# A change to a kernel

A Trainium2 kernel in raw Bass for eight cores. Each change is traced through the code before it is run; then its result is given, and at the end why.

## The inputs

From the reference program:

~~~python
D_MODEL = 4096
BATCH = 2
SEQ = 4096
DEPTH = 1
N_BRANCHES = 2
POOL_WIDTH = D_MODEL // 2
CONV_WIDTH = D_MODEL // 2
POOL_WINDOWS = (2, 4, 8, 16)
N_POOL_GROUPS = len(POOL_WINDOWS)
POOL_GROUP_DIM = POOL_WIDTH // N_POOL_GROUPS
CONV_K = 3
NORM_EPS = 1e-6
SPLIT_SIZES = (POOL_WIDTH, POOL_WIDTH, CONV_WIDTH, CONV_WIDTH, CONV_WIDTH, CONV_WIDTH,
               N_BRANCHES * D_MODEL)
PROJ_WIDTH = sum(SPLIT_SIZES)
SPLIT_POINTS = tuple(int(v) for v in np.cumsum(SPLIT_SIZES)[:-1])
def setup_inputs(seed: int = 0) -> dict:
    key = jax.random.key(seed)
    ks = jax.random.split(key, 11)
    d = D_MODEL
    x = jax.random.normal(ks[0], (BATCH, SEQ, d), jnp.float32)
    norm_w = 1.0 + 0.02 * jax.random.normal(ks[1], (DEPTH, d), jnp.float32)
    w_in = jax.random.normal(ks[2], (DEPTH, d, PROJ_WIDTH), jnp.float32) * d ** -0.5
    pool_w = jax.random.normal(ks[3], (DEPTH, N_POOL_GROUPS, POOL_GROUP_DIM, POOL_GROUP_DIM), jnp.float32) * POOL_GROUP_DIM ** -0.5
    pool_scale = 1.0 + 0.1 * jax.random.normal(ks[4], (DEPTH, POOL_WIDTH), jnp.float32)
    conv_w = jax.random.normal(ks[5], (DEPTH, CONV_K, CONV_WIDTH), jnp.float32) * CONV_K ** -0.5
    conv_b = 0.02 * jax.random.normal(ks[6], (DEPTH, CONV_WIDTH), jnp.float32)
    gate_b = 0.02 * jax.random.normal(ks[7], (DEPTH, N_BRANCHES, d), jnp.float32)
    w_branch = jax.random.normal(ks[8], (DEPTH, N_BRANCHES, POOL_WIDTH, d), jnp.float32) * POOL_WIDTH ** -0.5
    w_out = jax.random.normal(ks[9], (DEPTH, d, d), jnp.float32) * d ** -0.5
    final_norm_w = 1.0 + 0.02 * jax.random.normal(ks[10], (d,), jnp.float32)
    return {"x": x, "norm_w": norm_w, "w_in": w_in, "pool_w": pool_w,
            "pool_scale": pool_scale, "conv_w": conv_w, "conv_b": conv_b,
            "gate_b": gate_b, "w_branch": w_branch, "w_out": w_out,
            "final_norm_w": final_norm_w}
~~~

## The kernel

This version passes the check below. Parts that the changes do not touch are left out, as marked.

~~~python
import contextlib
import numpy as np
import concourse.bass as bass
import concourse.mybir as mybir
from concourse.bass_utils import run_bass_kernel_spmd
F32 = mybir.dt.float32
BF16 = mybir.dt.bfloat16
AF = mybir.ActivationFunctionType
ALU = mybir.AluOpType
NCORES = 8
D = 4096
TH = 512
T = 2 * TH
HALO = 16
TU = HALO + T
EPS = 1e-6
WINDOWS = (2, 4, 8, 16)
PC_NORMW = 0
PC_PSCALE = 32
PC_CW0 = 48
PC_CW1 = 64
PC_CW2 = 80
PC_CB = 96
PC_GB0 = 112
PC_GB1 = 144
PC_FNW = 176
NPRM = 208
M3, M1, M5, M7, M4, M6, M2 = range(7)
NT = 7
FIRST = 2
GROUPS = []
# ... lines 32 to 34 left out
        GROUPS += [("uc", _p), ("cc", _p), ("bc", _p), ("zc", _p)]
GROUPS += [("gt", _n) for _n in range(FIRST + 4, 29)] + [("gl", _n) for _n in (29, 30, 31)] + [("gh", _n) for _n in (29, 30, 31)]
NA = len(GROUPS)
GATES = [(_n % 2, _n // 2) for _n in range(32)]
BRANCHES = ([(0, 0), (0, 1), (1, 0), (1, 1)] + [(_n % 2, _n // 2) for _n in range(4, 28)]
            + [(0, 14), (0, 15), (1, 14), (1, 15)])
GROUPS += [("br", _n) for _n in range(32)]
NB = len(GROUPS)
GROUPS += [("wl", _n) for _n in range(3)] + [("wh", _n) for _n in range(3)] + [("wo", _n) for _n in range(3, 16)]
NG = len(GROUPS)
HALF_KINDS = ("gl", "gh", "br", "wl", "wh")
PLACE, TURN, BEFORE = [], [], []
# ... lines 47 to 57 left out
HALO_KINDS = ("up", "uc", "cc")
HALOS_BEFORE = [0]
for _k, _i in GROUPS:
    HALOS_BEFORE.append(HALOS_BEFORE[-1] + (_k in HALO_KINDS))
LEVELS_BEFORE = [0]
for _n in range(8):
    LEVELS_BEFORE.append(LEVELS_BEFORE[-1] + 2 * (_n // 2 + 1))
WIN_PAIRS = [g for g in GROUPS[:NA] if g[0] not in ("gl", "gh")] + [("gt", _n) for _n in (29, 30, 31)]
WIN_INDEX = {g: n for n, g in enumerate(WIN_PAIRS)}
WSLOT = 2048
RAW = {"22": 0, "21": 1, "12": 2, "11": 3}
RAW_ORDER = ("22", "21", "12", "11")
def has_halo(g):
    return GROUPS[g][0] in HALO_KINDS
def build_program():
    nc = bass.Bass("TRN2", target_bir_lowering=False)
    x_d = nc.dram_tensor("x", [16, 128, 4 * TH], F32, kind="ExternalInput").ap()
    xh_d = nc.dram_tensor("xh", [128, 32 * HALO], F32, kind="ExternalInput").ap()
    prm_d = nc.dram_tensor("prm", [128, NPRM], F32, kind="ExternalInput").ap()
    pos_d = nc.dram_tensor("pos", [128, 16], F32, kind="ExternalInput").ap()
    win_d = nc.dram_tensor("win", [len(WIN_PAIRS), 4, 128, 2048], F32, kind="ExternalInput").ap()
    pw_d = nc.dram_tensor("pw", [4, 128, 2048], F32, kind="ExternalInput").ap()
    wf_d = nc.dram_tensor("wf", [8, 128, 2048], F32, kind="ExternalInput").ap()
    wbr_d = nc.dram_tensor("wbr", [32, 4, 128, 1024], F32, kind="ExternalInput").ap()
    wo_d = nc.dram_tensor("wo", [16, 4, 128, 2048], F32, kind="ExternalInput").ap()
    out_d = nc.dram_tensor("outT", [16, 128, 4 * TH], F32, kind="ExternalOutput").ap()
    ys_d = nc.dram_tensor("ys_hold", [NT, 128, 16 * TH], BF16).ap()
    gate_d = nc.dram_tensor("gate_hold", [32, 128, 4 * TH], F32).ap()
    mg_d = nc.dram_tensor("mg_hold", [NT, 128, 16 * TH], BF16).ap()
    xn_d = nc.dram_tensor("xn_hold", [16, 128, 4 * TH], F32).ap()
    es = contextlib.ExitStack()
    with es:
        def sbuf(name, cols, dt):
            return es.enter_context(nc.sbuf_tensor(name, [128, cols], dt))
        AREA = 16 * NT * TH // 2
        WCOLS = 2 * TU
        BIG = sbuf("BIG", AREA + 2 * WCOLS, F32)
        WR = sbuf("WR", 11 * WSLOT, BF16)
        SV = sbuf("SV", 7 * TH, F32)
        PL = sbuf("PL", 8 * TH, BF16)
        STG = sbuf("STG", NT * TH, BF16)
        PW = sbuf("PW", 2048, BF16)
# ... lines 100 to 105 left out
        ps = [es.enter_context(nc.psum_tensor(f"ps{i}", [128, 512], F32)) for i in range(8)]
        def semaphore(name):
            return es.enter_context(nc.semaphore(name))
        def semaphores(names):
            return [semaphore(n) for n in names.split()]
        pe_prod, pe_h21, pe_h12, pe_halo, pe_mix, pe_hsum, pe_sums, pe_first, pe_fsum = semaphores(
            "pe_prod pe_h21 pe_h12 pe_halo pe_mix pe_hsum pe_sums pe_first pe_fsum")
        s3_copied, s1_copied, s4_copied, ha_copied, hb_copied = semaphores(
            "s3_copied s1_copied s4_copied ha_copied hb_copied")
        zp_silu, zc_silu, y_scaled, gate_sig, x_squared, xh_squared, hrs_root, rs_root, h_copied, first_sig = semaphores(
            "zp_silu zc_silu y_scaled gate_sig x_squared xh_squared hrs_root rs_root h_copied first_sig")
        xn_squared, frs_root = semaphores("xn_squared frs_root")
        t3_made, t1_made, t7_made, t4_made, t6_made = semaphores("t3_made t1_made t7_made t4_made t6_made")
        c12_made, d2_made, c11_made, c21_made, d1_made, c22_made = semaphores(
            "c12_made d2_made c11_made c21_made d1_made c22_made")
        ones_set, inv_min, inv_set, acc_made, hacc_made, mean_made, rs_made = semaphores(
            "ones_set inv_min inv_set acc_made hacc_made mean_made rs_made")
        hmean_made, hrs_made, h_raw, h_sums, hh_made = semaphores("hmean_made hrs_made h_raw h_sums hh_made")
        lvl_made, pl_made, t16_made, pl_fixed, pool_y, pool_tiles = semaphores(
            "lvl_made pl_made t16_made pl_fixed pool_y pool_tiles")
        cv_made, y_tap1, y_tap0, y_gated, conv_y, conv_tiles = semaphores(
            "cv_made y_tap1 y_tap0 y_gated conv_y conv_tiles")
        gh_made, xl_made, g_mul, m_raw, m_tiles = semaphores("gh_made xl_made g_mul m_raw m_tiles")
        xn_made, facc_made, fmean_made, frs_made, fin_made = semaphores("xn_made facc_made fmean_made frs_made fin_made")
        w_in = [semaphore(f"w{i}") for i in range(16)]
        pw_in, prm_in, pos_in, xh_in = semaphores("pw_in prm_in pos_in xh_in")
        x_in = [semaphore(f"x{i}") for i in range(16)]
        ys_out, mg_out, first_out = semaphores("ys_out mg_out first_out")
        gate_out = [semaphore(f"go{i}") for i in range(3)]
        gate_in = [semaphore(f"gi{i}") for i in range(4)]
        lo_in = [semaphore(f"lo{i}") for i in range(NT)]
        hi_in = [semaphore(f"hi{i}") for i in range(NT)]
        xr_in = [semaphore(f"xr{i}") for i in range(3)]
        xn_out = [semaphore(f"xo{i}") for i in range(3)]
        out_done = semaphore("out_done")
        block = es.enter_context(nc.Block())
        BIGb = BIG[:, :].bitcast(BF16)
        TILES = BIGb[:, 0:16 * NT * TH].rearrange("q (p t c) -> q p t c", p=16, t=NT)
        WA = BIG[:, AREA:AREA + WCOLS]
        WB = BIG[:, AREA + WCOLS:AREA + 2 * WCOLS]
        PLf = PL[:, :].bitcast(F32)
# ... lines 147 to 152 left out
        D2 = SV[:, 6 * TH:7 * TH]
        def tile(p, t):
            return BIGb[:, (p * NT + t) * TH:(p * NT + t + 1) * TH]
        def stg(t):
            return STG[:, t * TH:(t + 1) * TH]
        def raw(g, which, cols):
            at = (4 * (PLACE[g] // 2) + RAW[which]) * WSLOT + PLACE[g] % 2 * 1024
            return WR[:, at:at + cols]
        def shared(i, cols):
            return WR[:, (8 + i) * WSLOT:(8 + i) * WSLOT + cols]
        def wcols(g):
            return 1024 if GROUPS[g][0] in HALF_KINDS else 2048
        def weights(g, m):
            n = wcols(g)
            return {M3: shared(0, n), M1: shared(1, n), M4: shared(2, n), M5: raw(g, "22", n), M7: raw(g, "21", n),
                    M6: raw(g, "12", n), M2: raw(g, "11", n)}[m]
        def bank(g, name):
            return ps[4 * (g % 2) + "ABCD".index(name)]
        def halo_bank(g):
            return bank(g + 1, "B")
        def pcol(c):
            return prm[:, c:c + 1]
        def chunk(area, ch):
            return area[:, ch * T:(ch + 1) * T]
        def quadrant(area, th, ch):
            return area[:, ch * T + th * TH:ch * T + (th + 1) * TH]
        def padded(area, ch):
            return area[:, ch * TU:(ch + 1) * TU]
        def gate_area(n):
            return PLf if n < FIRST + 4 or n == 31 else WA if n % 2 == 0 else WB
        def gate_store(n):
            return (0, n - FIRST) if n < FIRST + 4 else (0, 4) if n == 31 else (1 + n % 2, (n - FIRST - 4) // 2)
        SHARED3 = WR[:, 8 * WSLOT:11 * WSLOT].rearrange("q (i c) -> q i c", i=3)[:, :, 1024:2048].bitcast(F32)
        PIECES = [WR[:, (8 + i) * WSLOT + 1024:(9 + i) * WSLOT].bitcast(F32) for i in range(3)] + [PWf[:, 512:1024]]
        GATE_BUF = [None, WB, WA, PLf]
        def gate_quadrant(n, th, ch):
            if n % 4 == 0:
                return PIECES[2 * ch + th]
            return quadrant(GATE_BUF[n % 4], th, ch)
        def gate_loaded(n):
            return (32 if n % 4 == 0 else 16) * (n // 4 + 1)
        XR = [WA, WB, PLf]
        def dest(g, th, ch):
            kind, n = GROUPS[g]
            if kind in ("up", "uc"):
                return padded(WA, ch)[:, HALO + th * TH:HALO + (th + 1) * TH]
            if kind in ("zp", "cc"):
                return quadrant(WB, th, ch)
            if kind in ("bc", "zc"):
                return quadrant(WA, th, ch)
            if kind in ("gt", "gl"):
                return quadrant(gate_area(n), th, ch)
            return {(0, 0): D2, (0, 1): S3[g % 2], (1, 0): S4[g % 2], (1, 1): S1[g % 2]}[th, ch]
        def pool_chunk(n, ch):
            return 4 * (n // 2) + n % 2 + 2 * ch
        def tensor_program(t):
            def bank_free(g, name):
                if g < 2:
                    t.wait_ge(first_sig, FIRST_OUT.index(4 * g + "ABCD".index(name)) + 1)
                    return
                t.wait_ge({"A": c22_made, "B": d2_made, "C": c11_made, "D": c21_made}[name], g - 1)
                kind, n = GROUPS[g - 2]
                if kind == "zp":
                    t.wait_ge(pool_y, 4 * (n + 1))
            def activations(g, m):
                kind, n = GROUPS[g]
                if g == 0:
                    t.wait_ge(h_sums, 16 * 5)
                    t.wait_ge(h_copied, 16 * 2)
                elif kind == "br":
                    t.wait_ge((lo_in if BRANCHES[n][0] == 0 else hi_in)[m], 16)
                elif kind == "wl":
                    t.wait_ge(lo_in[m], 32)
                elif kind == "wh":
                    t.wait_ge(hi_in[m], 32)
            def operand(g, m, k):
                kind, n = GROUPS[g]
                upper = kind in ("gh", "wh") or kind == "br" and BRANCHES[n][0] == 1
                return tile(8 * upper + k, m)
            def product(g, m, name, fresh, halo=None):
                K = wcols(g) // 128
                w = weights(g, m)
                activations(g, m)
                ins = None
                for k in range(K):
                    if GROUPS[g][0] == "wh" and k == K - 1 and m == M3:
                        t.wait_ge(m_tiles, 16)
                    if halo is not None:
                        which, ch, first, made = halo
# ... lines 242 to 247 left out
                    ins = t.matmul(bank(g, name)[:, 0:TH], w[:, k * 128:(k + 1) * 128], operand(g, m, k),
                                   start=fresh and k == 0, stop=k == K - 1, skip_group_check=not fresh)
                ins.then_inc(pe_prod, 1)
            def loaded(g, which):
                t.wait_ge(w_in[4 * PLACE[g] + RAW[which]], 16 * TURN[g])
# ... lines 253 to 330 left out
        SQ = [PLf[:, 0:T], PLf[:, T:2 * T]]
        XP = [BIG[:, p * 4 * TH:(p + 1) * 4 * TH] for p in range(16)]
        ACC = SV[:, 0:T]
        RSA = SV[:, 2 * TH:4 * TH]
        RSB = SV[:, 4 * TH:6 * TH]
        HX = STGf[:, 2 * TH:3 * TH]
        HSQ = STGf[:, 0:TH]
        HRS = D2[:, 0:64]
        HRAW = [PL[:, 0:4 * TH], PL[:, 4 * TH:8 * TH]]
        FIRST_OUT = [0, 5, 2, 1, 3, 4, 6, 7]
        FIRST_SEM = [0, 1, 2, 3, 8, 9, 10, 11]
        FACC = [STGf[:, 0:TH], STGf[:, TH:2 * TH]]
        FSQ = STGf[:, 2 * TH:3 * TH]
        FRS = STGf[:, 0:T]
        FROOT = SV[:, 0:T]
        def scalar_program(a):
# ... lines 347 to 364 left out
            for p in range(16):
                a.wait_ge(h_raw, 2 * (p + 1))
                a.activation(out=tile(p, M3), in_=HRAW[p % 2][:, 0:TH], func=AF.Copy).then_inc(h_copied, 1)
                a.activation(out=tile(p, M4), in_=HRAW[p % 2][:, 3 * TH:4 * TH], func=AF.Copy).then_inc(h_copied, 1)
            a.wait_ge(h_copied, 16 * 2)
            a.wait_ge(h_sums, 16 * 5)
            a.wait_ge(pe_first, 16)
            for b in FIRST_OUT:
                n, ch, th = b // 4, b // 2 % 2, b % 2
                br, m = GATES[n]
                a.activation(out=quadrant((PLf, WB)[n], th, ch), in_=ps[b][:, 0:TH], func=AF.Sigmoid,
                             bias=pcol((PC_GB0, PC_GB1)[br] + m + 16 * ch)).then_inc(first_sig, 1)
            def copies_free(g):
                if g < 2:
# ... lines 379 to 382 left out
                if kind == "gh":
                    a.wait_ge(gh_made, 4 * (n - 28))
                elif kind == "br":
                    a.wait_ge(g_mul, 4 * (n + 1))
                elif kind == "wl":
                    a.wait_ge(xl_made, 4 * (n + 1))
                elif kind in ("wh", "wo"):
                    a.wait_ge(xn_made, 4 * (n + 1))
                else:
                    a.wait_ge(c22_made, g - 1)
            def functions(g):
                kind, n = GROUPS[g]
                if kind == "zp":
                    a.wait_ge(c22_made, g + 1)
                    for ch in range(2):
                        a.activation(out=chunk(WB, ch), in_=chunk(WB, ch), func=AF.Silu).then_inc(zp_silu, 1)
                elif kind == "cc":
                    a.wait_ge(cv_made, 6 * (n + 1))
# ... lines 401 to 404 left out
                elif kind == "zc":
                    a.wait_ge(c22_made, g + 1)
                    for ch in range(2):
                        a.activation(out=chunk(WA, ch), in_=chunk(WA, ch), func=AF.Silu).then_inc(zc_silu, 1)
                elif kind in ("gt", "gh"):
                    br, m = GATES[n]
                    if kind == "gt":
                        a.wait_ge(c22_made, g + 1)
                    else:
                        a.wait_ge(gh_made, 4 * (n - 28))
                    for ch in range(2):
                        area = chunk(gate_area(n), ch)
                        a.activation(out=area, in_=area, func=AF.Sigmoid,
                                     bias=pcol((PC_GB0, PC_GB1)[br] + m + 16 * ch)).then_inc(gate_sig, 1)
                elif kind in ("wh", "wo"):
                    for i in range(4):
# ... lines 421 to 430 left out
            for g in range(NG):
# ... lines 432 to 440 left out
                if has_halo(g):
# ... lines 442 to 452 left out
                    for ch, copied in ((0, ha_copied), (1, hb_copied)):
                        to = hc[:, ch * HALO:(ch + 1) * HALO] if kind == "cc" else padded(WA, ch)[:, 0:HALO]
                        a.activation(out=to, in_=halo_bank(g)[:, ch * HALO:(ch + 1) * HALO],
                                     func=AF.Copy).then_inc(copied, 1)
                a.wait_ge(pe_prod, NT * g + M4 + 1)
                a.activation(out=S4[i], in_=bank(g, "D")[:, 0:TH], func=AF.Copy).then_inc(s4_copied, 1)
            functions(NG - 1)
            a.wait_ge(fmean_made, 2)
            a.activation(out=FROOT, in_=FRS, func=AF.Sqrt).then_inc(frs_root, 1)
        def vector_program(v):
            def add(out, in0, in1):
                return v.tensor_tensor(out=out, in0=in0, in1=in1, op=ALU.add)
            def sub(out, in0, in1):
                return v.tensor_tensor(out=out, in0=in0, in1=in1, op=ALU.subtract)
            def mul(out, in0, in1):
                return v.tensor_tensor(out=out, in0=in0, in1=in1, op=ALU.mult)
            def loaded(g, which):
                v.wait_ge(w_in[4 * PLACE[g] + RAW[which]], 16 * TURN[g])
            def sums_first(g):
                n = wcols(g)
                if GROUPS[g] == ("wo", 3):
                    v.wait_ge(m_raw, 64)
                loaded(g, "22")
                loaded(g, "12")
                if g:
                    v.wait_ge(pe_prod, NT * (g - 1) + M3 + 1)
                sub(shared(0, n), raw(g, "12", n), raw(g, "22", n)).then_inc(t3_made, 1)
                loaded(g, "11")
                if g:
                    v.wait_ge(pe_prod, NT * (g - 1) + M1 + 1)
                add(shared(1, n), raw(g, "11", n), raw(g, "22", n)).then_inc(t1_made, 1)
            def sum_t4(g):
                n = wcols(g)
                loaded(g, "21")
                if g:
                    v.wait_ge(pe_prod, NT * (g - 1) + M4 + 1)
                sub(shared(2, n), raw(g, "21", n), raw(g, "11", n)).then_inc(t4_made, 1)
            def sum_t7(g):
                n = wcols(g)
                if has_halo(g):
                    v.wait_ge(pe_h21, HALOS_BEFORE[g] + 1)
                add(raw(g, "21", n), raw(g, "21", n), raw(g, "22", n)).then_inc(t7_made, 1)
            def sum_t6(g):
                n = wcols(g)
                if has_halo(g):
                    v.wait_ge(pe_h12, HALOS_BEFORE[g] + 1)
                add(raw(g, "12", n), raw(g, "11", n), raw(g, "12", n)).then_inc(t6_made, 1)
            def area_free(g):
                kind, n = GROUPS[g]
                if kind == "up" and n == 0:
                    v.wait_ge(h_raw, 32)
                elif kind == "up" and n % 2 or kind == "zp" and n % 2 == 0 or kind == "uc" and n % 2 == 0:
                    v.wait_ge(pl_fixed, 2 * (n if kind == "up" else n + 2))
                elif kind == "up" or kind in ("uc", "cc") and n % 2:
                    v.wait_ge(conv_y, 4 * n)
                elif kind == "zp":
                    v.wait_ge(pool_y, 4 * n)
                elif kind == "cc":
                    v.wait_ge(pool_y, 4 * (n + 2))
                elif kind == "bc":
                    v.wait_ge(y_tap0, 2 * (n + 1))
                elif kind == "zc":
                    v.wait_ge(y_gated, 2 * (n + 1))
                elif kind in ("gt", "gl"):
                    buf, before = gate_store(n)
                    if before:
                        v.wait_ge(gate_out[buf], 16 * before)
                    elif n >= FIRST + 4:
                        v.wait_ge(conv_y, 32)
                elif kind == "gh" and n > 29:
                    v.wait_ge(gh_made, 4 * (n - 29))
                elif kind == "br" and n == 0:
                    v.wait_ge(gh_made, 12)
                elif kind == "br":
                    v.wait_ge(g_mul, 4 * n)
                elif kind == "wl" and n == 0:
                    v.wait_ge(g_mul, 4 * 32)
                elif kind == "wl":
                    v.wait_ge(xl_made, 4 * n)
                elif kind == "wh" and n == 0:
                    v.wait_ge(xl_made, 12)
                elif kind in ("wh", "wo"):
                    v.wait_ge(xn_made, 4 * n)
            def c12(g):
                area_free(g)
                v.wait_ge(s3_copied, g + 1)
                v.wait_ge(pe_prod, NT * g + M5 + 1)
                add(dest(g, 0, 1), bank(g, "B")[:, 0:TH], S3[g % 2]).then_inc(c12_made, 1)
            def c11(g):
                v.wait_ge(s4_copied, g + 1)
                v.tensor_tensor(out=D2, in0=S4[g % 2], in1=bank(g, "B")[:, 0:TH], op=ALU.subtract).then_inc(d2_made, 1)
                v.wait_ge(pe_prod, NT * g + M7 + 1)
                v.wait_ge(d2_made, g + 1)
                add(dest(g, 0, 0), bank(g, "C")[:, 0:TH], D2).then_inc(c11_made, 1)
            def c21_c22(g):
                v.wait_ge(pe_prod, NT * g + M2 + 1)
                v.wait_ge(s1_copied, g + 1)
                v.tensor_tensor(out=S1[g % 2], in0=S1[g % 2], in1=bank(g, "D")[:, 0:TH],
                                op=ALU.subtract).then_inc(d1_made, 1)
                add(dest(g, 1, 0), bank(g, "D")[:, 0:TH], S4[g % 2]).then_inc(c21_made, 1)
                v.wait_ge(d1_made, g + 1)
                add(dest(g, 1, 1), bank(g, "A")[:, 0:TH], S1[g % 2]).then_inc(c22_made, 1)
            def tiles_of(dst, made):
                add(dst(M1), dst(M3), dst(M4))
                add(dst(M5), dst(M3), dst(M7))
                add(dst(M2), dst(M6), dst(M4))
                sub(dst(M7), dst(M7), dst(M4))
                sub(dst(M6), dst(M6), dst(M3)).then_inc(made, 1)
            RAW_TILE = {(0, 0): M3, (0, 1): M7, (1, 0): M6, (1, 1): M4}
            def up_pool(g, n):
                G = n // 2
# ... lines 564 to 573 left out
                for ch in range(2):
                    if n or ch:
                        v.wait_ge(pl_fixed, 2 * n + ch)
                    U = padded(WA, ch)
# ... lines 578 to 595 left out
            def stg_free(n):
                if n:
                    v.wait_ge(ys_out, 16 * n)
            def zp_y(n):
                stg_free(4 * (n // 2) + n % 2)
                v.wait_ge(zp_silu, 2 * (n + 1))
                for i in range(4):
                    ch, th = i // 2, i % 2
                    v.wait_ge(pe_mix, 4 * n + i + 1)
                    v.scalar_tensor_tensor(out=stg(RAW_TILE[th, ch]), in0=bank(GROUPS.index(("zp", n)), "BCDA"[i])[:, 0:TH],
                                           scalar=pcol(PC_PSCALE + pool_chunk(n, ch)), in1=quadrant(WB, th, ch),
                                           op0=ALU.mult, op1=ALU.mult).then_inc(pool_y, 1)
            def zp_tiles(n):
                v.wait_ge(pool_y, 4 * (n + 1))
                tiles_of(stg, pool_tiles)
            def cc_v(g, n):
                v.wait_ge(c22_made, g + 1)
                for ch in range(2):
                    for th in range(2):
                        V = padded(WA, ch)[:, HALO + th * TH:HALO + (th + 1) * TH]
                        mul(V, V, quadrant(WB, th, ch)).then_inc(cv_made, 1)
                    v.wait_ge((ha_copied, hb_copied)[ch], HALOS_BEFORE[g] + 1)
                    Vh = padded(WA, ch)[:, 0:HALO]
                    mul(Vh, Vh, hc[:, ch * HALO:(ch + 1) * HALO]).then_inc(cv_made, 1)
            def cc_taps(n):
                for tap, col, made in ((1, PC_CW1, y_tap1), (2, PC_CW0, y_tap0)):
                    for ch in range(2):
                        c = n + 8 * ch
                        if tap == 1:
                            v.wait_ge(y_scaled, 2 * n + ch + 1)
                            v.wait_ge(cv_made, 6 * (n + 1))
                        else:
                            v.wait_ge(y_tap1, 2 * n + ch + 1)
                        v.scalar_tensor_tensor(out=chunk(WB, ch), in0=padded(WA, ch)[:, HALO - tap:TU - tap],
                                               scalar=pcol(col + c), in1=chunk(WB, ch), op0=ALU.mult,
                                               op1=ALU.add).then_inc(made, 1)
            def bc_gate(g, n):
                v.wait_ge(c22_made, g + 1)
                v.wait_ge(y_tap0, 2 * (n + 1))
                for ch in range(2):
                    mul(chunk(WB, ch), chunk(WB, ch), chunk(WA, ch)).then_inc(y_gated, 1)
            def zc_y(n):
                stg_free(4 * (n // 2) + 2 + n % 2)
                v.wait_ge(y_gated, 2 * (n + 1))
                for ch in range(2):
                    v.wait_ge(zc_silu, 2 * n + ch + 1)
                    for th in range(2):
                        mul(stg(RAW_TILE[th, ch]), quadrant(WB, th, ch), quadrant(WA, th, ch)).then_inc(conv_y, 1)
            def zc_tiles(n):
                v.wait_ge(conv_y, 4 * (n + 1))
                tiles_of(stg, conv_tiles)
            def gate_add(g, n):
                v.wait_ge(c22_made, g + 1)
                for th in range(2):
                    for ch in range(2):
                        q = quadrant(gate_area(n), th, ch)
                        add(q, q, dest(g, th, ch)).then_inc(gh_made, 1)
            def br_gate(g, n):
                br, m = BRANCHES[n]
                v.wait_ge(gate_in[n % 4], gate_loaded(n))
                v.wait_ge(c22_made, g + 1)
                for th in range(2):
                    for ch in range(2):
                        q = gate_quadrant(n, th, ch)
                        mul(q, q, dest(g, th, ch)).then_inc(g_mul, 1)
                if br == 0:
                    return
                n0 = BRANCHES.index((0, m))
                dst = stg
                if m == 15:
                    v.wait_ge(pe_prod, NT * NB)
                    def dst(t):
                        return tile(15, t)
                if m == 0:
                    v.wait_ge(ys_out, 16 * 16)
                elif m < 15:
                    v.wait_ge(mg_out, 16 * m)
                v.wait_ge(g_mul, 4 * (n + 1))
                for th in range(2):
                    for ch in range(2):
                        add(dst(RAW_TILE[th, ch]), gate_quadrant(n0, th, ch), gate_quadrant(n, th, ch)).then_inc(m_raw, 1)
                v.wait_ge(m_raw, 4 * (m + 1))
                tiles_of(dst, m_tiles)
            def wo_add(g, n):
                v.wait_ge(xr_in[n % 3], 16 * (n // 3 + 1))
                v.wait_ge(c22_made, g + 1)
                for ch in range(2):
                    for th in range(2):
                        q = quadrant(XR[n % 3], th, ch)
                        add(q, q, dest(g, th, ch)).then_inc(xl_made if GROUPS[g][0] == "wl" else xn_made, 1)
            def wo_squares(n):
                for i in range(4):
                    ch, th = i // 2, i % 2
                    k = 4 * n + i
                    v.wait_ge(xn_squared, k + 1)
                    if k < 2:
                        v.sem_inc(facc_made, 1)
                        continue
                    v.wait_ge(facc_made, k)
                    add(FACC[th], FACC[th], FSQ).then_inc(facc_made, 1)
            def first_use(g):
                kind, n = GROUPS[g]
# ... lines 698 to 709 left out
                    br_gate(g, n)
                elif kind == "gh":
                    gate_add(g, n)
                elif kind in ("wl", "wh", "wo"):
                    wo_add(g, n)
            def second_use(g):
                kind, n = GROUPS[g]
                if kind == "zp":
                    zp_tiles(n)
                elif kind == "zc":
                    zc_tiles(n)
                elif kind in ("wh", "wo"):
                    wo_squares(n)
# ... lines 723 to 731 left out
            for i in range(5):
                half = 256 >> i
                v.wait_ge(hacc_made, i + 1)
                add(HSQ[:, 0:half], HSQ[:, 0:half], HSQ[:, half:2 * half]).then_inc(hacc_made, 1)
            v.wait_ge(pe_hsum, 1)
            v.tensor_scalar(out=HRS[:, 0:16], in0=ps[2][:, 0:HALO], scalar1=1.0 / D, scalar2=EPS, op0=ALU.mult,
                            op1=ALU.add).then_inc(hmean_made, 1)
            v.wait_ge(hrs_root, 1)
            v.reciprocal(out=HRS[:, 32:48], in_=HRS[:, 16:32]).then_inc(hrs_made, 1)
# ... lines 741 to 761 left out
            for p in range(16):
                H = HRAW[p % 2]
# ... lines 764 to 821 left out
        FINAL_ORDER = [13, 14, 15] + list(range(13))
        def final_area(n):
            if n >= 13:
                return XR[n % 3]
            if n < 2:
                return WR[:, 4 * n * 1024:4 * (n + 1) * 1024].bitcast(F32)
            return BIG[:, (n - 2) * 4 * TH:(n - 1) * 4 * TH]
        def sync_program(s):
# ... lines 830 to 832 left out
            for p in range(16):
                s.dma_start(out=XP[p], in_=x_d[p]).then_inc(x_in[p], 16)
            s.wait_ge(first_sig, 8)
            for n in range(FIRST):
                br, m = GATES[n]
                s.dma_start(out=gate_d[2 * m + br], in_=(PLf, WB)[n][:, 0:4 * TH]).then_inc(first_out, 16)
            def gate_away(n):
                br, m = GATES[n]
                s.wait_ge(gate_sig, 2 * (n + 1 - FIRST))
                s.dma_start(out=gate_d[2 * m + br], in_=gate_area(n)[:, 0:4 * TH]).then_inc(
                    gate_out[gate_store(n)[0]], 16)
            STG3 = STG[:, :].rearrange("q (t c) -> q t c", t=NT)
            for kind, n in GROUPS[:NA]:
                if kind == "zp" or kind == "zc":
                    c = n if kind == "zp" else 8 + n
                    s.wait_ge(pool_tiles if kind == "zp" else conv_tiles, n + 1)
                    s.dma_start(out=ys_d[:, :, c * TH:(c + 1) * TH].rearrange("t q c -> q t c"),
                                in_=STG3).then_inc(ys_out, 16)
                elif kind == "gt":
                    gate_away(n)
            def residual(n):
                s.dma_start(out=XR[n % 3][:, 0:4 * TH], in_=x_d[n]).then_inc(xr_in[n % 3], 16)
            def gates_back(n):
                br, m = BRANCHES[n]
                if n % 4:
                    s.dma_start(out=GATE_BUF[n % 4][:, 0:4 * TH], in_=gate_d[2 * m + br]).then_inc(gate_in[n % 4], 16)
                    return
                g4 = gate_d[2 * m + br].rearrange("q (i c) -> q i c", i=4)
                s.dma_start(out=SHARED3, in_=g4[:, 0:3]).then_inc(gate_in[0], 16)
                s.dma_start(out=PIECES[3], in_=g4[:, 3]).then_inc(gate_in[0], 16)
            def at_group(kind, n):
                return NT * GROUPS.index((kind, n))
            s.wait_ge(pe_mix, 32)
            s.wait_ge(pe_prod, at_group("gl", 29))
            s.wait_ge(gate_out[0], 16 * 4)
            gates_back(0)
            s.wait_ge(ys_out, 16 * 16)
            for m in range(NT):
                s.wait_ge(pe_prod, at_group("gl", 31) + m + 1)
                s.dma_start(out=TILES[:, 0:8, m], in_=ys_d[m][:, 0:8 * TH].rearrange("q (p c) -> q p c", p=8)).then_inc(
                    lo_in[m], 16)
            gate_away(29)
            s.wait_ge(gate_out[2], 16 * 12)
            gates_back(1)
            gate_away(30)
            s.wait_ge(gate_out[1], 16 * 13)
            gates_back(2)
            for m in range(NT):
                s.wait_ge(pe_prod, at_group("gh", 31) + m + 1)
                s.dma_start(out=TILES[:, 8:16, m],
                            in_=ys_d[m][:, 8 * TH:16 * TH].rearrange("q (p c) -> q p c", p=8)).then_inc(hi_in[m], 16)
            gate_away(31)
            s.wait_ge(gate_out[0], 16 * 5)
            gates_back(3)
            def merged_out(m):
                s.wait_ge(m_tiles, m + 1)
                s.dma_start(out=mg_d[:, :, m * TH:(m + 1) * TH].rearrange("t q c -> q t c"), in_=STG3).then_inc(mg_out, 16)
            for m in range(14):
                merged_out(m)
                for n in range(4, 32):
                    if BRANCHES[n - 4][1] == m:
                        gates_back(n)
            s.wait_ge(mg_out, 16 * 14)
            for m in range(NT):
                s.wait_ge(pe_prod, NT * (NA + 29) + m + 1)
                s.dma_start(out=TILES[:, 0:8, m], in_=mg_d[m][:, 0:8 * TH].rearrange("q (p c) -> q p c", p=8)).then_inc(
                    lo_in[m], 16)
            merged_out(14)
            residual(0)
            s.wait_ge(mg_out, 16 * 15)
            for m in range(NT):
                s.wait_ge(pe_prod, NT * (NB - 1) + m + 1)
                s.dma_start(out=TILES[:, 8:15, m],
                            in_=mg_d[m][:, 8 * TH:15 * TH].rearrange("q (p c) -> q p c", p=7)).then_inc(hi_in[m], 16)
            s.wait_ge(m_tiles, 16)
            residual(1)
            residual(2)
            for n in range(13):
                s.wait_ge(xn_made, 4 * (n + 1))
                s.wait_ge(xn_squared, 4 * (n + 1))
                s.dma_start(out=xn_d[n], in_=XR[n % 3][:, 0:4 * TH]).then_inc(xn_out[n % 3], 16)
                s.wait_ge(xn_out[n % 3], 16 * (n // 3 + 1))
                residual(n + 3)
            s.wait_ge(pe_prod, NT * (NG - 1))
            for n in range(2):
                s.dma_start(out=final_area(n), in_=xn_d[n]).then_inc(x_in[n], 16)
            s.wait_ge(pe_prod, NT * NG)
            for n in range(2, 13):
                s.dma_start(out=final_area(n), in_=xn_d[n]).then_inc(x_in[n], 16)
            for i, n in enumerate(FINAL_ORDER):
                s.wait_ge(fin_made, 2 * (i + 1))
# ... lines 924 to 970 left out
def _columns(kind, n):
    if kind in ("up", "zp"):
        a = 4 * (n // 2) + n % 2
        a, b = a, a + 2
        return (a, b) if kind == "up" else (16 + a, 16 + b)
    if kind in ("uc", "bc", "cc", "zc"):
        base = {"uc": 32, "bc": 48, "cc": 64, "zc": 80}[kind]
        return base + n, base + n + 8
    br, m = GATES[n]
    return 96 + 32 * br + m, 96 + 32 * br + m + 16
def _blocks(w, lo, hi, a, b):
    out = []
    for rows in (lo, hi):
        for c in (a, b):
            out.append(np.concatenate([w[r * 128:(r + 1) * 128, c * 128:(c + 1) * 128] for r in rows], axis=1))
    return np.stack(out)
def _prep_inputs(x, norm_w, w_in, pool_w, pool_scale, conv_w, conv_b, gate_b, w_branch, w_out, final_norm_w):
    f = np.float32
    x = np.asarray(x, f)
    B, S, _ = x.shape
    xf = x.reshape(B * S, D)
    per_core = (B * S) // NCORES
    def colmat(v, n):
        return np.asarray(v, f).reshape(n, 128).T
# ... lines 995 to 1004 left out
    lo, hi = list(range(16)), list(range(16, 32))
# ... lines 1006 to 1016 left out
    wbr = np.stack([_blocks(wb[0], pool_lo, pool_hi, m, m + 16) if br == 0 else
                    _blocks(wb[1], list(range(8)), list(range(8, 16)), m, m + 16) for br, m in BRANCHES])
    wout = np.asarray(w_out[0], f)
    wo = np.stack([_blocks(wout, lo, hi, m, m + 16) for m in range(16)])
    in_maps = []
    for c in range(NCORES):
        t0 = c * per_core
# ... lines 1024 to 1033 left out
_NC_CACHE = {}
def kernel(x, norm_w, w_in, pool_w, pool_scale, conv_w, conv_b, gate_b, w_branch, w_out, final_norm_w):
    in_maps, (B, S) = _prep_inputs(x, norm_w, w_in, pool_w, pool_scale, conv_w, conv_b, gate_b, w_branch, w_out,
                                   final_norm_w)
    if "nc" not in _NC_CACHE:
        _NC_CACHE["nc"] = build_program()
    nc = _NC_CACHE["nc"]
    res = run_bass_kernel_spmd(nc, in_maps, core_ids=list(range(NCORES)))
    outs = []
    for c in range(NCORES):
        o = np.asarray(res.results[c]["outT"]).reshape(16, 128, 2, T)
        outs.append(o.transpose(3, 2, 0, 1).reshape(T, D))
    return np.concatenate(outs, axis=0).reshape(B, S, D).astype(np.float32)
~~~

## The check

Each version is built for the chip and then run in the instruction-level simulator with its race detector on. The run must end, and the outputs must be finite and agree with the reference within bounds. A version can fail by a data race, a semaphore race, a deadlock, NaN or inf, wrong values, a read of memory that it has not written, or a refusal by the build. The simulator fills memory that was never written with NaN and refuses most reads of bytes that still belong to an earlier tile. The race detector takes semaphore waits and drains, with what follows from them, as order. Queue order serves between TensorE's matmuls and transposes, except in the row-tile case below; on another engine it does not order a compute instruction's write after an earlier compute instruction's read, whatever the distance. It also counts as data races, when nothing orders them, two engines on one PSUM bank and 32-partition quadrant, reads included; two matmuls from different row tiles of one tiling mode into one bank and quadrant; and two Pool instructions in which different Q7 cores both read or both write the same 16 partitions, the cores being counted from each operand's start partition. A wait on an engine's compute instruction covers its earlier compute instructions. Most reads of SBUF or PSUM bytes last written under another tensor's name are refused, padding included.

## Change 1, to the kernel above

~~~diff
--- before.py
+++ after.py
@@ -35,9 +35,11 @@
         GROUPS += [("uc", _p), ("cc", _p), ("bc", _p), ("zc", _p)]
 GROUPS += [("gt", _n) for _n in range(FIRST + 4, 29)] + [("gl", _n) for _n in (29, 30, 31)] + [("gh", _n) for _n in (29, 30, 31)]
 NA = len(GROUPS)
-GATES = [(_n % 2, _n // 2) for _n in range(32)]
-BRANCHES = ([(0, 0), (0, 1), (1, 0), (1, 1)] + [(_n % 2, _n // 2) for _n in range(4, 28)]
-            + [(0, 14), (0, 15), (1, 14), (1, 15)])
+GATES = [(_n % 2, _n // 2) for _n in range(4, 32)] + [(1, 1), (0, 0), (0, 1), (1, 0)]
+BRANCHES = ([(0, 0), (0, 1), (1, 0), (1, 1)] + [(_n % 2, _n // 2) for _n in range(4, 26)]
+            + [(0, 13), (0, 14), (0, 15), (1, 13), (1, 14), (1, 15)])
+SLOT = list(range(16))
+SLOT[6], SLOT[13], SLOT[7], SLOT[14] = 13, 6, 14, 7
 GROUPS += [("br", _n) for _n in range(32)]
 NB = len(GROUPS)
 GROUPS += [("wl", _n) for _n in range(3)] + [("wh", _n) for _n in range(3)] + [("wo", _n) for _n in range(3, 16)]
@@ -125,7 +127,7 @@
             "lvl_made pl_made t16_made pl_fixed pool_y pool_tiles")
         cv_made, y_tap1, y_tap0, y_gated, conv_y, conv_tiles = semaphores(
             "cv_made y_tap1 y_tap0 y_gated conv_y conv_tiles")
-        gh_made, xl_made, g_mul, m_raw, m_tiles = semaphores("gh_made xl_made g_mul m_raw m_tiles")
+        gh_made, xl_made, xh_made, g_mul, m_raw, m_tiles = semaphores("gh_made xl_made xh_made g_mul m_raw m_tiles")
         xn_made, facc_made, fmean_made, frs_made, fin_made = semaphores("xn_made facc_made fmean_made frs_made fin_made")
         w_in = [semaphore(f"w{i}") for i in range(16)]
         pw_in, prm_in, pos_in, xh_in = semaphores("pw_in prm_in pos_in xh_in")
@@ -184,14 +186,18 @@
             return (0, n - FIRST) if n < FIRST + 4 else (0, 4) if n == 31 else (1 + n % 2, (n - FIRST - 4) // 2)
         SHARED3 = WR[:, 8 * WSLOT:11 * WSLOT].rearrange("q (i c) -> q i c", i=3)[:, :, 1024:2048].bitcast(F32)
         PIECES = [WR[:, (8 + i) * WSLOT + 1024:(9 + i) * WSLOT].bitcast(F32) for i in range(3)] + [PWf[:, 512:1024]]
-        GATE_BUF = [None, WB, WA, PLf]
+        GATE_BUF = [WB, WA, PLf]
+        def gate_place(n):
+            return 1 if n == 31 else n % 4
+        def gate_follows(n):
+            return 29 if n == 31 else n - 4
         def gate_quadrant(n, th, ch):
-            if n % 4 == 0:
+            if gate_place(n) == 3:
                 return PIECES[2 * ch + th]
-            return quadrant(GATE_BUF[n % 4], th, ch)
+            return quadrant(GATE_BUF[gate_place(n)], th, ch)
         def gate_loaded(n):
-            return (32 if n % 4 == 0 else 16) * (n // 4 + 1)
-        XR = [WA, WB, PLf]
+            return 32 * (n // 4 + 1) if gate_place(n) == 3 else 16 * (n // 4 + (n == 31))
+        XR = [WB, PLf, WA]
         def dest(g, th, ch):
             kind, n = GROUPS[g]
             if kind in ("up", "uc"):
@@ -202,6 +208,8 @@
                 return quadrant(WA, th, ch)
             if kind in ("gt", "gl"):
                 return quadrant(gate_area(n), th, ch)
+            if kind == "wl" and n < 2:
+                return quadrant(XR[n], th, ch)
             return {(0, 0): D2, (0, 1): S3[g % 2], (1, 0): S4[g % 2], (1, 1): S1[g % 2]}[th, ch]
         def pool_chunk(n, ch):
             return 4 * (n // 2) + n % 2 + 2 * ch
@@ -235,6 +243,8 @@
                 activations(g, m)
                 ins = None
                 for k in range(K):
+                    if GROUPS[g][0] == "wl" and k == K - 2 and m == M3:
+                        t.wait_ge(m_tiles, 15)
                     if GROUPS[g][0] == "wh" and k == K - 1 and m == M3:
                         t.wait_ge(m_tiles, 16)
                     if halo is not None:
@@ -384,8 +394,10 @@
                     a.wait_ge(gh_made, 4 * (n - 28))
                 elif kind == "br":
                     a.wait_ge(g_mul, 4 * (n + 1))
-                elif kind == "wl":
-                    a.wait_ge(xl_made, 4 * (n + 1))
+                elif kind == "wl" and n == 2:
+                    a.wait_ge(xl_made, 4)
+                elif kind == "wh" and n < 2:
+                    a.wait_ge(xh_made, 4 * (n + 1))
                 elif kind in ("wh", "wo"):
                     a.wait_ge(xn_made, 4 * (n + 1))
                 else:
@@ -471,7 +483,7 @@
             def sums_first(g):
                 n = wcols(g)
                 if GROUPS[g] == ("wo", 3):
-                    v.wait_ge(m_raw, 64)
+                    v.wait_ge(xn_made, 8)
                 loaded(g, "22")
                 loaded(g, "12")
                 if g:
@@ -526,12 +538,12 @@
                 elif kind == "br":
                     v.wait_ge(g_mul, 4 * n)
                 elif kind == "wl" and n == 0:
-                    v.wait_ge(g_mul, 4 * 32)
-                elif kind == "wl":
-                    v.wait_ge(xl_made, 4 * n)
+                    v.wait_ge(m_raw, 64)
                 elif kind == "wh" and n == 0:
-                    v.wait_ge(xl_made, 12)
-                elif kind in ("wh", "wo"):
+                    v.wait_ge(xl_made, 4)
+                elif kind == "wh":
+                    v.wait_ge(xh_made, 4 * n)
+                elif kind == "wo":
                     v.wait_ge(xn_made, 4 * n)
             def c12(g):
                 area_free(g)
@@ -652,7 +664,10 @@
                         add(q, q, dest(g, th, ch)).then_inc(gh_made, 1)
             def br_gate(g, n):
                 br, m = BRANCHES[n]
-                v.wait_ge(gate_in[n % 4], gate_loaded(n))
+                if n < 3:
+                    v.wait_ge(gate_sig, 2 * (29 + n + 1 - FIRST))
+                else:
+                    v.wait_ge(gate_in[gate_place(n)], gate_loaded(n))
                 v.wait_ge(c22_made, g + 1)
                 for th in range(2):
                     for ch in range(2):
@@ -662,13 +677,13 @@
                     return
                 n0 = BRANCHES.index((0, m))
                 dst = stg
-                if m == 15:
-                    v.wait_ge(pe_prod, NT * NB)
+                if m >= 13:
+                    v.wait_ge(pe_prod, NT * (NB if m == 15 else GROUPS.index(("br", BRANCHES.index((0, 15)))) + 1))
                     def dst(t):
-                        return tile(15, t)
-                if m == 0:
+                        return tile(SLOT[m], t)
+                elif m == 0:
                     v.wait_ge(ys_out, 16 * 16)
-                elif m < 15:
+                else:
                     v.wait_ge(mg_out, 16 * m)
                 v.wait_ge(g_mul, 4 * (n + 1))
                 for th in range(2):
@@ -677,12 +692,24 @@
                 v.wait_ge(m_raw, 4 * (m + 1))
                 tiles_of(dst, m_tiles)
             def wo_add(g, n):
-                v.wait_ge(xr_in[n % 3], 16 * (n // 3 + 1))
+                v.wait_ge(xr_in[n % 3], 16 * (n // 3 + (n % 3 == 2)))
                 v.wait_ge(c22_made, g + 1)
                 for ch in range(2):
                     for th in range(2):
                         q = quadrant(XR[n % 3], th, ch)
                         add(q, q, dest(g, th, ch)).then_inc(xl_made if GROUPS[g][0] == "wl" else xn_made, 1)
+            def wh_add(g, n):
+                v.wait_ge(c22_made, g + 1)
+                for ch in range(2):
+                    for th in range(2):
+                        q = quadrant(XR[n], th, ch)
+                        add(q, q, dest(g, th, ch)).then_inc(xh_made, 1)
+                v.wait_ge(gate_in[3], 32 * (7 + n + 1))
+                for ch in range(2):
+                    for th in range(2):
+                        q = quadrant(XR[n], th, ch)
+                        v.wait_ge(xh_made, 4 * n + 2 * ch + th + 1)
+                        add(q, q, PIECES[2 * ch + th]).then_inc(xn_made, 1)
             def wo_squares(n):
                 for i in range(4):
                     ch, th = i // 2, i % 2
@@ -710,7 +737,9 @@
                     br_gate(g, n)
                 elif kind == "gh":
                     gate_add(g, n)
-                elif kind in ("wl", "wh", "wo"):
+                elif kind == "wh" and n < 2:
+                    wh_add(g, n)
+                elif kind in ("wl", "wh") and n == 2 or kind == "wo":
                     wo_add(g, n)
             def second_use(g):
                 kind, n = GROUPS[g]
@@ -841,6 +870,12 @@
                 s.wait_ge(gate_sig, 2 * (n + 1 - FIRST))
                 s.dma_start(out=gate_d[2 * m + br], in_=gate_area(n)[:, 0:4 * TH]).then_inc(
                     gate_out[gate_store(n)[0]], 16)
+            def block_out(n):
+                s.wait_ge(xn_made, 4 * (n + 1))
+                s.wait_ge(xn_squared, 4 * (n + 1))
+                s.dma_start(out=xn_d[n], in_=XR[n % 3][:, 0:4 * TH]).then_inc(xn_out[n % 3], 16)
+                s.wait_ge(xn_out[n % 3], 16 * (n // 3 + 1))
+                residual(n + 3)
             STG3 = STG[:, :].rearrange("q (t c) -> q t c", t=NT)
             for kind, n in GROUPS[:NA]:
                 if kind == "zp" or kind == "zc":
@@ -852,67 +887,61 @@
                     gate_away(n)
             def residual(n):
                 s.dma_start(out=XR[n % 3][:, 0:4 * TH], in_=x_d[n]).then_inc(xr_in[n % 3], 16)
+            def pieces_in(src):
+                four = src.rearrange("q (i c) -> q i c", i=4)
+                s.dma_start(out=SHARED3, in_=four[:, 0:3]).then_inc(gate_in[3], 16)
+                s.dma_start(out=PIECES[3], in_=four[:, 3]).then_inc(gate_in[3], 16)
             def gates_back(n):
                 br, m = BRANCHES[n]
-                if n % 4:
-                    s.dma_start(out=GATE_BUF[n % 4][:, 0:4 * TH], in_=gate_d[2 * m + br]).then_inc(gate_in[n % 4], 16)
-                    return
-                g4 = gate_d[2 * m + br].rearrange("q (i c) -> q i c", i=4)
-                s.dma_start(out=SHARED3, in_=g4[:, 0:3]).then_inc(gate_in[0], 16)
-                s.dma_start(out=PIECES[3], in_=g4[:, 3]).then_inc(gate_in[0], 16)
+                place = gate_place(n)
+                if place == 3:
+                    pieces_in(gate_d[2 * m + br])
+                else:
+                    s.dma_start(out=GATE_BUF[place][:, 0:4 * TH], in_=gate_d[2 * m + br]).then_inc(gate_in[place], 16)
             def at_group(kind, n):
                 return NT * GROUPS.index((kind, n))
-            s.wait_ge(pe_mix, 32)
-            s.wait_ge(pe_prod, at_group("gl", 29))
-            s.wait_ge(gate_out[0], 16 * 4)
-            gates_back(0)
             s.wait_ge(ys_out, 16 * 16)
             for m in range(NT):
                 s.wait_ge(pe_prod, at_group("gl", 31) + m + 1)
                 s.dma_start(out=TILES[:, 0:8, m], in_=ys_d[m][:, 0:8 * TH].rearrange("q (p c) -> q p c", p=8)).then_inc(
                     lo_in[m], 16)
-            gate_away(29)
-            s.wait_ge(gate_out[2], 16 * 12)
-            gates_back(1)
-            gate_away(30)
-            s.wait_ge(gate_out[1], 16 * 13)
-            gates_back(2)
+            s.wait_ge(pe_mix, 32)
+            s.wait_ge(gate_out[1], 16 * 12)
+            gates_back(3)
             for m in range(NT):
                 s.wait_ge(pe_prod, at_group("gh", 31) + m + 1)
                 s.dma_start(out=TILES[:, 8:16, m],
                             in_=ys_d[m][:, 8 * TH:16 * TH].rearrange("q (p c) -> q p c", p=8)).then_inc(hi_in[m], 16)
-            gate_away(31)
-            s.wait_ge(gate_out[0], 16 * 5)
-            gates_back(3)
             def merged_out(m):
                 s.wait_ge(m_tiles, m + 1)
-                s.dma_start(out=mg_d[:, :, m * TH:(m + 1) * TH].rearrange("t q c -> q t c"), in_=STG3).then_inc(mg_out, 16)
-            for m in range(14):
+                s.dma_start(out=mg_d[:, :, SLOT[m] * TH:(SLOT[m] + 1) * TH].rearrange("t q c -> q t c"),
+                            in_=STG3).then_inc(mg_out, 16)
+            def gates_behind(m):
+                for n in range(4, 32):
+                    if BRANCHES[gate_follows(n)][1] == m:
+                        gates_back(n)
+            for m in range(13):
                 merged_out(m)
-                for n in range(4, 32):
-                    if BRANCHES[n - 4][1] == m:
-                        gates_back(n)
-            s.wait_ge(mg_out, 16 * 14)
+                gates_behind(m)
+            s.wait_ge(mg_out, 16 * 13)
             for m in range(NT):
-                s.wait_ge(pe_prod, NT * (NA + 29) + m + 1)
-                s.dma_start(out=TILES[:, 0:8, m], in_=mg_d[m][:, 0:8 * TH].rearrange("q (p c) -> q p c", p=8)).then_inc(
+                s.wait_ge(pe_prod, at_group("br", BRANCHES.index((0, 15))) + m + 1)
+                s.dma_start(out=TILES[:, 0:6, m], in_=mg_d[m][:, 0:6 * TH].rearrange("q (p c) -> q p c", p=6)).then_inc(
                     lo_in[m], 16)
-            merged_out(14)
-            residual(0)
-            s.wait_ge(mg_out, 16 * 15)
+            s.wait_ge(m_tiles, 14)
+            gates_behind(13)
             for m in range(NT):
                 s.wait_ge(pe_prod, NT * (NB - 1) + m + 1)
                 s.dma_start(out=TILES[:, 8:15, m],
                             in_=mg_d[m][:, 8 * TH:15 * TH].rearrange("q (p c) -> q p c", p=7)).then_inc(hi_in[m], 16)
+            s.wait_ge(m_tiles, 15)
+            pieces_in(x_d[0])
             s.wait_ge(m_tiles, 16)
-            residual(1)
             residual(2)
+            s.wait_ge(xn_made, 4)
+            pieces_in(x_d[1])
             for n in range(13):
-                s.wait_ge(xn_made, 4 * (n + 1))
-                s.wait_ge(xn_squared, 4 * (n + 1))
-                s.dma_start(out=xn_d[n], in_=XR[n % 3][:, 0:4 * TH]).then_inc(xn_out[n % 3], 16)
-                s.wait_ge(xn_out[n % 3], 16 * (n // 3 + 1))
-                residual(n + 3)
+                block_out(n)
             s.wait_ge(pe_prod, NT * (NG - 1))
             for n in range(2):
                 s.dma_start(out=final_area(n), in_=xn_d[n]).then_inc(x_in[n], 16)
@@ -1017,7 +1046,8 @@
     wbr = np.stack([_blocks(wb[0], pool_lo, pool_hi, m, m + 16) if br == 0 else
                     _blocks(wb[1], list(range(8)), list(range(8, 16)), m, m + 16) for br, m in BRANCHES])
     wout = np.asarray(w_out[0], f)
-    wo = np.stack([_blocks(wout, lo, hi, m, m + 16) for m in range(16)])
+    merged = [SLOT.index(k) for k in range(16)]
+    wo = np.stack([_blocks(wout, merged, [k + 16 for k in merged], m, m + 16) for m in range(16)])
     in_maps = []
     for c in range(NCORES):
         t0 = c * per_core
~~~

### Trace

1. The hunks in order.
 - `GATES`, `BRANCHES`, `SLOT`: new gate order, new order of the last six branches, a permutation of merged blocks over tile slots.
 - New semaphore `xh_made`.
 - `GATE_BUF`, `gate_place`, `gate_follows`, `gate_loaded`, `XR`: WA, WB, PLf and the pieces change roles.
 - `dest`: wl 0 and 1 go straight to `XR[n]`.
 - `product`: wl waits `m_tiles` 15 at k = 6.
 - `copies_free`, `sums_first`, `area_free`: new waits.
 - `br_gate`: gates 0 to 2 stay in SBUF, and m >= 13 goes into tiles.
 - `wo_add`, new `wh_add`, `first_use`.
 - Sync: stores of gates 29 to 31 dropped, `pieces_in`, `gates_behind`, `block_out`, lo load of six blocks.
 - Host: rows of `wo` permuted.

2. Gate indices. `GATES[29..31]` = (0,0), (0,1), (1,0) = `BRANCHES[0..2]`. `gate_area` gives 29 WB, 30 WA, 31 PLf; `GATE_BUF` gives places 0, 1, 2 the same WB, WA, PLf. Branch 3 is (1,1) = `GATES[28]`, which is "gt" and stored. Weights and biases index `GATES[n]` on host and device alike. The resident gates agree.

3. Are the resident gates finished when read? `gate_sig, 2 * (29 + n + 1 - FIRST)` is 56 for n = 0; gates 2 to 29 give 28 * 2 = 56. For n = 2 it is 60, through gate 31. The sigmoids lie before br's copies or one group later on ScalarE, so the counts are reachable.

4. Dropped store waits. Gate 28 has store index (28-6)//2 = 11 on `gate_out[1]`, the twelfth; `gates_back(3)` waits 16 * 12. The other gates are read from n = 4 on, after `m_tiles` 1. VectorE, in `area_free`, has waited `gate_out[2]` 16 * 11 (gate 29; stores 7 to 27 are 11) and `gate_out[0]` 64 (gate 31), and its later increments carry that to sync. Gates 0 and 1 rest on `first_out`, whose waiter is in left-out lines that the diff leaves alone.

5. Pieces before gate 3. The sync queue has already waited `at_group("gl", 31) + m + 1`, so every earlier full-width group's products are finished; half groups use columns 0 to 1023 of the shared slots, the pieces 1024 to 2047. `pe_mix` 32 frees PW. No overlap remains.

6. Reload order. `gates_behind(0)`: n = 4 (place 0) and 6 (place 2), after branches 0 and 2 merged. m = 1: 5 and 7. Middle, m = 11: branches 22, 23 free, n = 26, 27 load. m = 12: 28 and 29. m = 13: n = 30 follows 26 in PLf; n = 31 follows 29 in WA by `gate_follows`. Pairs: m = 13 uses 26 (PLf) and 29 (WA); m = 14 uses 27 (pieces) and 30 (PLf); m = 15 uses 28 (WB) and 31 (WA). Each buffer is refilled only after the `m_tiles` count of its last reader. Counts: n = 4 waits 16, n = 29 waits 112, n = 31 waits 16 * 8 = 128, the eighth load of place 1; n = 27 waits 224 = 7 * 32. They match.

7. Could tiles 6 and 7 be overwritten while TensorE reads them? The last lower-half branch is (0,15), n = 28. VectorE waits `pe_prod` for all of br 28 before m = 13; m = 15 waits `NT * NB`. The lo DMA takes slots 0 to 5, product by product of br 28. Slots 13 and 14 come from the hi DMA and hold m = 6 and 7, written to `mg_d` at `SLOT[m]`; `mg_out` 16 * 13 covers m = 0 to 12. wl has K = 8, so k = 6 waits `m_tiles` 15, covering m = 13 and 14 before either tile is read. `lo_in` 32 is two loads per m. That ordering is complete.

8. Host permutation: slot k holds m = `SLOT.index(k)`, and `merged` takes exactly those row chunks, with +16 for the high half. Slot 6 gets rows 13 and 29. Right.

9. wl 0 into WB, wl 1 into PLf. The first write waits `m_raw` 64, after the last read of WB (n = 28) and PLf (n = 30); a VectorE wait covers its earlier instructions. Is D2 safe in wl 1, where `area_free` waits nothing? The skill's vector page gives no completion from queue order alone. The reader is wl 0's c11 add; `d1_made` of wl 0 is incremented later and waited on in `c21_c22`, which covers it. Copies of later groups wait `c22_made` g-1 for wl 0 and 1.

10. wl 2 and wh 0: `wo_add(2)` waits `xr_in[2]` 16 (residual(2) after `m_tiles` 16 frees WA). `xl_made` reaches 4; wh 0's `area_free` wants 4. wh 1 wants `xh_made` 4, wh 2 wants 8, wo 3 wants `xn_made` 12 = three blocks. For wo 3 to 5 the `xr_in` counts are 16, 16, 32: first, first and second residual loads. All reachable.

11. `wh_add`. First add reads XR written by wl, which its `c22_made` wait on a later group covers. Second add waits `xh_made` per quadrant, then piece 2*ch+th, the same layout as the quadrant's column offset. `pieces_in(x_d[0])` follows `m_tiles` 15, after the last gate in pieces (27, m = 14); `gate_in[3]` 256. `pieces_in(x_d[1])` follows `xn_made` 4, so readers are done; wait 288. The skill's DMA page warns about sharing a semaphore between flights; here each wait takes the full sum, and the next pair starts only after it.

12. Does STG get reused too soon by FACC and FSQ? The last STG store is m = 12; sync waits `mg_out` 208 before the lo loads, and wl waits `lo_in`. Closed by that chain.

13. `sums_first` at wo 3 waits `xn_made` 8, protecting pieces from full-width sums. It is certain to end only if `first_use` of wh 1 precedes `sums_first` of wo 3 in VectorE's queue. The group loop is left out. Since `c12` of wh 2 needs `xh_made` 8, wh 1's use comes before wh 2's c12; whether it comes before the next group's sums is not printed.

14. End: `final_area` for 13 to 15 uses `XR[n % 3]` consistently with `residual`. `block_out` keeps the store, wait, reload order. One more semaphore stays below the 256 on the core, of which some are reserved.

15. Weighing: nothing printed fails. The riskiest new access is the direct write of m = 13 and 14 into tiles 6 and 7, closed by the `pe_prod` wait on br 28 and wl's `m_tiles` 15 wait. The residual risk is a deadlock from step 13's unseen order. The forecast is a pass.

Verdict before the run: it passes the check (chance of passing: 77 in 100).

### Result

The version passed the check. It also gave the right result on a Trainium2 chip.

## Why change 1 passed

A near version deadlocked:

~~~text
DeadlockException: Deadlock detected!
simulate(): machine quiescent with 5 timeline(s) still parked — deadlock:
  Core 0: DVE waits for SP, SP waits for DVE.
  Core 0: DVE is stuck at I-22708 (EventSemaphore, just before kernel.py:474): gi3 (Sem216) is 224 and must be >= 256. SP I-23820 (DMACopy, kernel.py:886) would add 16, but comes 1 instruction after I-23819, where SP is stuck; 5 more instructions would add to it.
  Core 0: SP is stuck at I-23819 (EventSemaphore, just before kernel.py:886): m_tiles (Sem165) is 15 and must be >= 16. DVE I-22725 (TensorTensor, kernel.py:472) would add 1, but comes 17 instructions after I-22708, where DVE is stuck.
[cut]
~~~

From that version to this one (the hunks that bear on the fault; 7 others are left out):

~~~diff
--- before.py
+++ after.py
@@ -188,10 +188,14 @@
         PIECES = [WR[:, (8 + i) * WSLOT + 1024:(9 + i) * WSLOT].bitcast(F32) for i in range(3)] + [PWf[:, 512:1024]]
         GATE_BUF = [WB, WA, PLf]
+        def gate_place(n):
+            return 1 if n == 31 else n % 4
+        def gate_follows(n):
+            return 29 if n == 31 else n - 4
         def gate_quadrant(n, th, ch):
-            if n % 4 == 3:
+            if gate_place(n) == 3:
                 return PIECES[2 * ch + th]
-            return quadrant(GATE_BUF[n % 4], th, ch)
+            return quadrant(GATE_BUF[gate_place(n)], th, ch)
         def gate_loaded(n):
-            return 32 * (n // 4 + 1) if n % 4 == 3 else 16 * (n // 4)
+            return 32 * (n // 4 + 1) if gate_place(n) == 3 else 16 * (n // 4 + (n == 31))
         XR = [WB, PLf, WA]
         def dest(g, th, ch):
@@ -662,5 +668,5 @@
                     v.wait_ge(gate_sig, 2 * (29 + n + 1 - FIRST))
                 else:
-                    v.wait_ge(gate_in[n % 4], gate_loaded(n))
+                    v.wait_ge(gate_in[gate_place(n)], gate_loaded(n))
                 v.wait_ge(c22_made, g + 1)
                 for th in range(2):
@@ -699,5 +705,5 @@
                         q = quadrant(XR[n], th, ch)
                         add(q, q, dest(g, th, ch)).then_inc(xh_made, 1)
-                v.wait_ge(gate_in[3], 32 * (8 + n + 1))
+                v.wait_ge(gate_in[3], 32 * (7 + n + 1))
                 for ch in range(2):
                     for th in range(2):
@@ -888,8 +894,9 @@
             def gates_back(n):
                 br, m = BRANCHES[n]
-                if n % 4 == 3:
+                place = gate_place(n)
+                if place == 3:
                     pieces_in(gate_d[2 * m + br])
                 else:
-                    s.dma_start(out=GATE_BUF[n % 4][:, 0:4 * TH], in_=gate_d[2 * m + br]).then_inc(gate_in[n % 4], 16)
+                    s.dma_start(out=GATE_BUF[place][:, 0:4 * TH], in_=gate_d[2 * m + br]).then_inc(gate_in[place], 16)
             def at_group(kind, n):
                 return NT * GROUPS.index((kind, n))
@@ -912,5 +919,5 @@
             def gates_behind(m):
                 for n in range(4, 32):
-                    if BRANCHES[n - 4][1] == m:
+                    if BRANCHES[gate_follows(n)][1] == m:
                         gates_back(n)
             for m in range(13):
@@ -928,13 +935,11 @@
                 s.dma_start(out=TILES[:, 8:15, m],
                             in_=mg_d[m][:, 8 * TH:15 * TH].rearrange("q (p c) -> q p c", p=7)).then_inc(hi_in[m], 16)
+            s.wait_ge(m_tiles, 15)
+            pieces_in(x_d[0])
             s.wait_ge(m_tiles, 16)
-            for n in range(3):
-                if n:
-                    s.wait_ge(xn_made, 4 * n)
-                pieces_in(x_d[n])
-                if n:
-                    block_out(n - 1)
-            block_out(2)
-            for n in range(3, 13):
+            residual(2)
+            s.wait_ge(xn_made, 4)
+            pieces_in(x_d[1])
+            for n in range(13):
                 block_out(n)
             s.wait_ge(pe_prod, NT * (NG - 1))
~~~

The riskiest place is the last gate reload, n = 31. `gates_behind(m)` is called only for m = 0 to 12 and for 13, and it issues n when `BRANCHES[gate_follows(n)][1] == m`.

In the near version gate 31 sat in the pieces (31 % 4 = 3) behind branch 27, which is (0,14). That needs a call with m = 14, and none is printed. The pieces then received only n = 3, 7, ..., 27: seven loads of 32, or 224. `br_gate` for n = 31 wanted 32 * 8 = 256. SP's next adds to gi3 came from `pieces_in(x_d[n])`, placed after `s.wait_ge(m_tiles, 16)`, and the sixteenth `m_tiles` needs branch 31. The message shows exactly this: gi3 is 224 and must be >= 256, `m_tiles` is 15 and must be >= 16. Its one add plus five more fit three calls of two DMAs.

Here `gate_place` returns 1 and `gate_follows` returns 29 for n = 31. Branch 29 is (1,13), so `gates_behind(13)` issues the load into WA, and `gate_loaded(31)` = 16 * 8 = 128 is the eighth load there. `pieces_in(x_d[0])` now waits only `m_tiles` 15, which branch 30 completes, and `wh_add` counts from 7. The rule, a wait needs an increment issued before its own dependents, comes from code and message.

The trace in hindsight. The forecast was right. Step 6 decided it: it ran `gates_behind` through m = 13, placed gate 31 in WA behind 29, and recounted 128 and 224. Step 11 closed the neighbouring risk, 256 and 288 on `gate_in[3]`. Step 13 left open whether wh 1's `first_use` is queued before wo 3's sums; the group loop is left out, and the run's end settles that it does not deadlock. Step 3's place for the sigmoids and step 4's `first_out` waiter also rested on left-out lines; no fault showed there.

To carry over. When buffers are rotated and the reuse order at the tail changes, list for every load index which call of the issuing loop actually issues it, and compare the semaphore total before the consumer with its wait.
